# A change to a kernel

A Trainium2 kernel in Tile. Each change is traced through the code before it is run; then its result is given, and at the end why.

## The inputs

From the reference program:

~~~python
D_MODEL = 1024
BATCH = 1
SEQ = 512
DEPTH = 1
N_META = 16
EPS = 1e-6
DA_HEADS = 4
DA_HEAD_DIM = 64
DA_V_DIM = 2 * DA_HEAD_DIM
DA_WIDTH = DA_HEADS * DA_V_DIM
ROPE_THETA = 500000.0
ROPE_DIM = DA_HEAD_DIM // 4
Q_BLOCK = 128
GLA_HEADS = 4
GLA_DK = 64
GLA_DV = 128
GLA_WIDTH = GLA_HEADS * GLA_DV
GLA_GATE_RANK = 16
GLA_TAU = 16.0
GLA_CHUNK = 64
MIX_WIDTH = DA_WIDTH + GLA_WIDTH
IN_SIZES = (DA_HEADS * 2 * DA_HEAD_DIM, DA_HEADS * 2 * DA_HEAD_DIM, DA_WIDTH, GLA_HEADS * GLA_DK, GLA_HEADS * GLA_DK, GLA_WIDTH, GLA_WIDTH, GLA_GATE_RANK, GLA_GATE_RANK)
IN_WIDTH = sum(IN_SIZES)
PEER_HEADS = 8
PEER_NKEYS = 128
PEER_EXPERTS = PEER_NKEYS * PEER_NKEYS
PEER_KEY_DIM = 128
PEER_TOPK = 16
PEER_BLOCK = 256
kernel_name = 'hymba_diffattn_gla_peer_encoder'
_drawn_inputs = setup_inputs
def setup_inputs(seed: int = 0) -> dict:
    key = jax.random.key(seed)
    ks = jax.random.split(key, 24)
    nrm = lambda k, shape, s: jax.random.normal(k, shape, jnp.float32) * s
    gain = lambda k, shape: 1.0 + 0.02 * jax.random.normal(k, shape, jnp.float32)
    return {
        'x': nrm(ks[0], (BATCH, SEQ, D_MODEL), 1.0),
        'meta_tokens': nrm(ks[1], (N_META, D_MODEL), 1.0),
        'ln1_w': gain(ks[2], (DEPTH, D_MODEL)),
        'w_in': nrm(ks[3], (DEPTH, D_MODEL, IN_WIDTH), D_MODEL ** -0.5),
        'da_lambda_q1': nrm(ks[4], (DEPTH, DA_HEAD_DIM), 0.1),
        'da_lambda_k1': nrm(ks[5], (DEPTH, DA_HEAD_DIM), 0.1),
        'da_lambda_q2': nrm(ks[6], (DEPTH, DA_HEAD_DIM), 0.1),
        'da_lambda_k2': nrm(ks[7], (DEPTH, DA_HEAD_DIM), 0.1),
        'da_subln_w': gain(ks[8], (DEPTH, DA_V_DIM)),
        'gla_gate_w2_f': nrm(ks[9], (DEPTH, GLA_GATE_RANK, GLA_HEADS * GLA_DK), GLA_GATE_RANK ** -0.5),
        'gla_gate_b_f': nrm(ks[10], (DEPTH, GLA_HEADS * GLA_DK), 0.1),
        'gla_gate_w2_b': nrm(ks[11], (DEPTH, GLA_GATE_RANK, GLA_HEADS * GLA_DK), GLA_GATE_RANK ** -0.5),
        'gla_gate_b_b': nrm(ks[12], (DEPTH, GLA_HEADS * GLA_DK), 0.1),
        'gla_norm_w': gain(ks[13], (DEPTH, GLA_DV)),
        'w_out': nrm(ks[14], (DEPTH, MIX_WIDTH, D_MODEL), MIX_WIDTH ** -0.5),
        'ln2_w': gain(ks[15], (DEPTH, D_MODEL)),
        'peer_w_q': nrm(ks[16], (DEPTH, D_MODEL, PEER_HEADS * 2 * PEER_KEY_DIM), D_MODEL ** -0.5),
        'peer_sub_keys': nrm(ks[17], (DEPTH, PEER_HEADS, 2, PEER_NKEYS, PEER_KEY_DIM), PEER_KEY_DIM ** -0.5),
        'peer_u': nrm(ks[18], (DEPTH, PEER_EXPERTS, D_MODEL), D_MODEL ** -0.5),
        'peer_v': nrm(ks[19], (DEPTH, PEER_EXPERTS, D_MODEL), PEER_HEADS ** -0.5),
        'final_norm_w': gain(ks[20], (D_MODEL,)),
    }
def setup_inputs(seed=0):
    import zlib
    import numpy as np
    out = dict(_drawn_inputs(seed))
    spreads = {}
    factors = {'da_subln_w': 31.382,
     'gla_gate_b_f': 2.972,
     'gla_gate_b_b': 3.164,
     'gla_norm_w': 44.652,
     'final_norm_w': 25.839,
     'ln2_w': 18.465}
    for name, (base, spread) in spreads.items():
        noise = np.random.default_rng([zlib.crc32(name.encode()), seed]).standard_normal(out[name].shape)
        drawn = base * np.exp(spread * noise) if base else spread * noise
        out[name] = jnp.asarray(drawn.astype(out[name].dtype))
    for name, factor in factors.items():
        out[name] = (out[name] * factor).astype(out[name].dtype)
    return out
~~~

## The kernel

This version passes the check below. Parts that the changes do not touch are left out, as marked.

~~~python
import math
from contextlib import ExitStack
import numpy as np
import concourse.bass as bass
import concourse.tile as tile
from concourse import mybir
F32 = mybir.dt.float32
F32R = mybir.dt.float32r
F16 = mybir.dt.float16
BF = mybir.dt.bfloat16
I32 = mybir.dt.int32
I16 = mybir.dt.int16
U32 = mybir.dt.uint32
AF = mybir.ActivationFunctionType
ALU = mybir.AluOpType
AX = mybir.AxisListType
ORDER_DEP = mybir.DependencyInfo(mybir.DependencyClass.NoSync, mybir.DependencyReason.DATA)
SYNC = mybir.DependencyInfo(mybir.DependencyClass.Sync, mybir.DependencyReason.DATA)
PSUM = bass.MemoryType.PSUM
DRAM = bass.MemoryType.DRAM
P = 128
D = 1024
KD = D // P
T = 512
NT = T // P
NM = 16
TM = T + NM
EPS = 1e-6
H = 4
LAM0 = 0.2
PH = 8
NK = 128
TOPK = 16
NE = NK * NK
LEVELS = [64, 32, 16, 8, 4, 2, 1]
ND = T - P
GS = 2.0 ** 14
SB = 3
AHEAD = 2
LAG = 3
GP = 0
GS0 = 12
C1 = 3.0
WB = 4
WL = 1
SC = 16
TK = 1, 1, 1, 1
RB = 2
PT = {'gemm': 'g', 'half': 'g', 'meta': 'p', 'fin': 'p', 'gate': 'p', 'pair': 'a', 'kn': 'a', 'state': 'a', 'go': 'a', 'wo': 'g', 'hs': 'a', 'nat': 'a'}
TBUF = {'e': 3, 'g': 6, 'q': 4, 'x': 2}
TMAP = {'aT': 'g', 'dg': 'g', 'dy': 'g', 'ef': 'e', 'garr': 'g', 'go': 'q', 'gy': 'q', 'kn': 'g', 'lga': 'g', 'lgm': 'g', 'pr': 'e', 'qx': 'g', 'rdst': 'x', 'rraw': 'q', 'rsh': 'q', 'rss': 'q', 'sT': 'g', 'sil': 'x', 'sq': 'g', 'sql': 'g', 'w2': 'g', 'xT': 'e', 'xr': 'g', 'zT': 'g'}
GA = 4
NSTG = 2
ET = 4
RI = 100
VS = 4
VR = 5
VG = 6
RA = 0.4
RV = 0.85
RUV = 2.75
LA = 56
NCAND = 80
TCA = {'schedule_with_timeline_sim': True}
ORDER = 'GGGxGGGGGGGkGGggvgqggukugguqugguuukuvgqgukqgwuwuuuwwwuuuww'
ATAG = 'a'
BTAG = '-p'
BL = 32
OB = 8
QI = 2
DN = 3
VL = 2
DM = 4
PF = 3, 13, 2
PG = 33, 49, 1
PU = 100
def _emit(ctx, tc, I, out):
    nc = tc.nc
    cst = ctx.enter_context(tc.tile_pool(name="cst", bufs=1))
    stm = ctx.enter_context(tc.tile_pool(name="stm", bufs=3))
    big = ctx.enter_context(tc.tile_pool(name="big", bufs=1))
    drm = ctx.enter_context(tc.tile_pool(name="drm", bufs=1, space=DRAM))
    psum = {}
    def bank(shape=(P, 512), tag="a"):
        pool, bufs = psum[tag]
        return pool.tile(list(shape), F32, name="bank" + tag, tag="bank" + tag, bufs=bufs)
    def load_c(name, shape, dt=F32):
        t_ = cst.tile(list(shape), dt, name=name)
        nc.sync.dma_start(out=t_, in_=I[name])
        return t_
    def load_b(name, n):
        t_ = cst.tile([P, n], F32, name=name)
        nc.sync.dma_start(out=t_, in_=I[name].to_broadcast([P, n]))
        return t_
    def fetch(src):
        raw = stm.tile([P, 1024], F32, name="raw", tag="raw", bufs=RB)
        nc.sync.dma_start(out=raw, in_=src)
        return raw
    def stream(src, bufs=SB, eng=None, raw=None):
        raw = fetch(src) if raw is None else raw
        hi = stm.tile([P, 1024], F32R, name="hi", tag="hi", bufs=bufs)
        nc.scalar.copy(hi, raw)
        lo = stm.tile([P, 1024], F32R, name="lo", tag="lo", bufs=bufs)
        (eng or nc.vector).tensor_sub(lo, raw, hi.bitcast(F32))
        return hi, lo
    plan, ready = [], []
    def nxt():
        while plan and len(ready) < AHEAD + 1:
            ready.append(stream(*plan.pop(0)))
        return ready.pop(0)
    def mm3(o, ah, al, bh, bl, start, stop):
        nc.tensor.matmul(o, lhsT=ah, rhs=bh, start=start, stop=False)
        nc.tensor.matmul(o, lhsT=ah, rhs=bl, start=False, stop=False)
        return nc.tensor.matmul(o, lhsT=al, rhs=bh, start=False, stop=stop)
    last = [None]
    def split(hi, lo, src, eng=None):
        last[0] = nc.scalar.copy(hi, src).ins.name
        (eng or nc.vector).tensor_sub(lo, src, hi.bitcast(F32))
    def rstd(dst, ss, n):
        ln = nc.scalar.activation(dst, ss, AF.Ln, scale=1.0 / n, bias=eps[:dst.shape[0]])
        nc.scalar.activation(dst, dst, AF.Exp, scale=-0.5)
        nc.vector.tensor_scalar(ss, ss, 1.0 / n, EPS, op0=ALU.mult, op1=ALU.add)
        nc.vector.tensor_mul(ss, ss, dst)
        nc.vector.scalar_tensor_tensor(ss, ss, -0.5, dst, op0=ALU.mult, op1=ALU.mult)
        nc.vector.scalar_tensor_tensor(dst, ss, 1.5, dst, op0=ALU.add, op1=ALU.mult)
        return ln.ins
    nc.scalar.preload_act_table_set("natural_log_exp_and_others")
    ident = cst.tile([P, P], F32, name="ident")
    eps = cst.tile([P, 1], F32, name="eps")
    nc.vector.memset(eps, EPS)
    hn0 = cst.tile([P, D], F32, name="hn0")
    acc0 = cst.tile([P, D], F32, name="acc0")
    ln2 = cst.tile([P, KD], F32, name="ln2")
    hrs = cst.tile([P, NT], F32, name="hrs")
    hrow = cst.tile([P, T], F32, name="hrow")
    io16 = cst.tile([P, TOPK], F32, name="io16")
    def half(name, tag, j, n):
        return big.tile([P, KD // 2, n], F32R, name=f"{name}{j}", tag=f"{tag}{j}")
    def halves(name, tag, n):
        ts = [half(name, tag, j, n) for j in range(2)]
        return lambda k: ts[k // 4][:, k % 4, :]
    act_hi, act_lo = halves("act_hi", "hi", TM), halves("act_lo", "lo", TM)
    hT_d = drm.tile([P, KD, ND], F32, name="hT_d")
    W_d = drm.tile([P, ND // BL, NK, BL], F32, name="W_d")
    A_d = drm.tile([P, NK, ND], F32, name="A_d")
    front = ExitStack()
    psf = ctx.enter_context(tc.tile_pool(name="psf", bufs=1, space=PSUM))
    psum.update(a=(psf, 4), g=(psf, 2), p=(psf, 2))
    f1 = front.enter_context(tc.tile_pool(name="f1", bufs=1))
    f2 = front.enter_context(tc.tile_pool(name="f2", bufs=2))
    def tz(name, shape, dt=F32):
        tag = "t" + TMAP[name]
        return f2.tile(list(shape), dt, name=name, tag=tag, bufs=TBUF[TMAP[name]])
    def fx(name, shape, tag, dt=F32):
        return f1.tile(list(shape), dt, name=name, tag=tag)
    def top16(a, ai, sc):
        nc.vector.max(a[:, 0:8], sc)
        nc.vector.max_index(ai[:, 0:8], a[:, 0:8], sc)
        nc.vector.match_replace(sc, a[:, 0:8], sc, -3.0e38)
        nc.vector.max(a[:, 8:16], sc)
        nc.vector.max_index(ai[:, 8:16], a[:, 8:16], sc)
    def topk2(a, b, sm, cand, tf, eq, zs):
        ts_ = tsv[:, b, 2 * a:2 * a + 2].rearrange("p t h c r -> p (t h) c r")
        ti_ = tiv[:, b, 2 * a:2 * a + 2].rearrange("p t h c r -> p (t h) c r")
        nc.vector.tensor_copy(tf, ti_)
        nc.vector.tensor_add(cand[:, :, 0:16], ts_[:, :, 1, :], ts_[:, :, 0, 0:1].to_broadcast([P, PH, 16]))
        nc.vector.tensor_add(cand[:, :, 16:72].rearrange("p h (a b) -> p h a b", b=8),
                             ts_[:, :, 1, None, 0:8].to_broadcast([P, PH, 7, 8]),
                             ts_[:, :, 0, 1:8, None].to_broadcast([P, PH, 7, 8]))
        nc.vector.tensor_add(cand[:, :, 72:80], ts_[:, :, 0, 8:16], ts_[:, :, 1, 0:1].to_broadcast([P, PH, 8]))
        bsv = sm("bsv")
        bp = sm("bp", U32)
        for h in range(PH):
            top16(bsv[:, h, :], bp[:, h, :], cand[:, h, :])
            if h % 4 == 3:
                yield
        gate = sm("gate")
        nc.vector.tensor_sub(gate, bsv, bsv[:, :, 0:1].to_broadcast([P, PH, TOPK]))
        g4 = gate.rearrange("p (t h) r -> p t (h r)", h=4)
        nc.vector.tensor_mul(g4, g4, hrs[:, 2 * a:2 * a + 2, None].to_broadcast([P, 2, 4 * TOPK]))
        nc.scalar.activation(gate, gate, AF.Exp)
        nc.vector.tensor_reduce(zs, gate, axis=AX.X, op=ALU.add)
        nc.vector.reciprocal(zs, zs)
        def th(v):
            return v.rearrange("p (t h) r -> p t h r", h=4)
        def dst(j):
            return sel[:, j, 2 * a:2 * a + 2, 4 * b:4 * b + 4, :]
        nc.vector.tensor_mul(dst(0), th(gate), th(zs[:, :, None].to_broadcast([P, PH, TOPK])))
        row = sm("row", U32)
        nc.vector.tensor_scalar(row, bp, 3, None, op0=ALU.logical_shift_right)
        nc.vector.tensor_scalar(bp, bp, 7, None, op0=ALU.bitwise_and)
        rf = sm("rf")
        cf = sm("cf")
        nc.vector.tensor_copy(rf, row)
        nc.vector.tensor_copy(cf, bp)
        t9 = sm("t9")
        nc.vector.scalar_tensor_tensor(t9, rf, 9.0, cf, op0=ALU.is_equal, op1=ALU.mult)
        t1 = sm("bsv")
        nc.vector.tensor_scalar(t1, rf, 1.0, 8.0, op0=ALU.is_equal, op1=ALU.mult)
        nc.vector.tensor_add(cf, cf, t1)
        nc.vector.tensor_sub(cf, cf, t9)
        nc.vector.tensor_scalar(rf, rf, -1.0, 0.0, op0=ALU.add, op1=ALU.max)
        nc.vector.tensor_add(rf, rf, t9)
        yield
        for j, pos in enumerate((rf, cf)):
            nc.vector.tensor_tensor(eq, pos[:, :, :, None].to_broadcast([P, PH, TOPK, TOPK]),
                                    io16[:, None, None, :].to_broadcast([P, PH, TOPK, TOPK]), op=ALU.is_equal)
            nc.vector.tensor_mul(eq, eq, tf[:, :, j, None, :].to_broadcast([P, PH, TOPK, TOPK]))
            nc.vector.tensor_add(eq[:, :, :, :8], eq[:, :, :, :8], eq[:, :, :, 8:])
            nc.vector.tensor_add(eq[:, :, :, :4], eq[:, :, :, :4], eq[:, :, :, 4:8])
            nc.vector.tensor_add(eq[:, :, :, :2], eq[:, :, :, :2], eq[:, :, :, 2:4])
            nc.vector.tensor_add(dst(1 + j), th(eq[:, :, :, 0]), th(eq[:, :, :, 1]))
            yield
    anchors = []
    GB = 32
    def gather(src, hk):
        r = gat[0]()
        g = nc.gpsimd.indirect_dma_start(out=r, out_offset=None, in_=src,
                                         in_offset=bass.IndirectOffsetOnAxis(ap=idx[:, hk:hk + 1], axis=0))
        if len(anchors) > 2:
            tc.add_manual_dep(g.ins, anchors[-3], SYNC, reason="pace")
        return r
    pend = []
    lag = [LAG]
    def use():
        half, hk, r = pend.pop(0)
        if half:
            nc.vector.scalar_tensor_tensor(acc0, r, sact[:, hk:hk + 1], acc0, op0=ALU.mult, op1=ALU.add)
            return
        nc.vector.tensor_tensor_reduce(r, r, hn0, scale=1.0, scalar=0.0, op0=ALU.mult, op1=ALU.add,
                                       accum_out=sact[:, hk:hk + 1])
        if hk % GB == GB - 1:
            w = slice(hk + 1 - GB, hk + 1)
            nc.scalar.activation(sact[:, w], sact[:, w], AF.Gelu)
            nc.vector.tensor_mul(sact[:, w], sact[:, w], gate0.rearrange("p h r -> p (h r)")[:, w])
    def flush():
        while pend:
            use()
    def sparse():
        for half in range(2):
            for hk in range(NK):
                if len(pend) > lag[0]:
                    use()
                pend.append((half, hk, gather(I["uv"[half]], hk)))
                yield
        flush()
    plan += [(I["win_n"][c],) for c in (4, 5)] + [(I["win_z"],)] + [(I["win_t"][c],) for c in (8, 10)]
    cnt = dict.fromkeys("vkqgGxuw", 0)
    for step in ORDER + "w" * (KD - ORDER.count("w")):
        n = cnt[step]
        cnt[step] += 1
        if step == "v":
            plan += [(I["win_n"][c],) for c in (2 * n, 2 * n + 1)]
        elif step in "kq":
            plan += [(I["win_t"][n + 4 * "kq".index(step)],)]
        elif step == "x":
            plan += [(I["win_t"][c],) for c in (9, 11)]
        elif step == "G" and n == 7:
            plan += [(I["win_n"][c],) for c in (8, 9)]
# ... lines 260 to 264 left out
    plan += [(I["wq"][c],) for c in range(16)]
    plan[:] = [(p_[0], SB, nc.gpsimd if PF[0] <= i < PF[1] and i % PF[2] == 0 or PG[0] <= i < PG[1] and i % PG[2] == 0 else None) for i, p_ in enumerate(plan)]
    ln1 = f1.tile([P, KD], F32, name="ln1")
    xT = [tz("xT", [P, 2, TM]) for _ in range(KD // 2)]
# ... lines 269 to 281 left out
    rsn = f1.tile([P, NT + 1], F32, name="rsn")
    nrs = f1.tile([P, NT + 1], F32, name="nrs")
    rsb = hn0[:, :TM]
    ss = f1.tile([P, NT + 1], F32, name="ss")
# ... lines 286 to 293 left out
    am = f1.tile([P, KD, 2, NM], F32R, name="am")
# ... lines 295 to 297 left out
    for t in range(NT + 1):
        r = P if t < NT else 2 * NM
        xt = xin[t // 2][:, t % 2, :] if t < NT else xin[2]
        nc.scalar.activation(xt[:r], xt[:r], AF.Square, accum_out=ss[:r, t:t + 1])
    rstd(rsn, ss, D)
    nc.vector.tensor_scalar(nrs, rsn, -1.0, None, op0=ALU.mult)
    def row_scale():
# ... lines 305 to 307 left out
        dm = f2.tile([NM, NM], F32, name="dm")
# ... lines 309 to 317 left out
    nc.sync.dma_start(out=ln2, in_=I["ln2"])
    nc.sync.dma_start(out=io16, in_=I["iota"][:, :TOPK].to_broadcast([P, TOPK]))
    ropc = fx("ropc", [P, TM], "ropc")
    nc.sync.dma_start(out=ropc, in_=I["ropc"])
# ... lines 322 to 325 left out
    def gemm_t(meta):
        hi, lo = nxt()
        hi = hi.rearrange("p (k m) -> p k m", m=P)
        lo = lo.rearrange("p (k m) -> p k m", m=P)
        res = []
        for w in ((slice(0, TM // 2), slice(TM // 2, TM)) if meta else (slice(0, T),)):
            b = bank(tag=PT["gemm"])[:, :w.stop - w.start]
            for k in range(KD):
                mm3(b, hi[:, k, :], lo[:, k, :], act_hi(k)[:, w], act_lo(k)[:, w], k == 0, k == KD - 1)
            res.append((w, b))
        return res
    def proj_rope(c, meta):
        n = TM if meta else T
        raw = tz("rraw", [P, TM])
        dst = tz("rdst", [P, TM])
        for w, b in gemm_t(meta):
            nc.scalar.copy(raw[:, w], b)
        rr = rrs[c % 2]
        for d in range(0, P, 64):
            nc.sync.dma_start(out=rr[d:d + 8, :n], in_=raw[d + 8:d + 16, :n])
            nc.sync.dma_start(out=rr[d + 8:d + 16, :n], in_=raw[d:d + 8, :n])
        nc.vector.tensor_mul(dst[:, :n], rr[:, :n], rops[:, :n])
        nc.gpsimd.tensor_mul(raw[:, :n], raw[:, :n], ropc[:, :n])
        nc.vector.tensor_add(dst[:, :n], dst[:, :n], raw[:, :n])
        st_ = [f2.tile([P, T], F32R, name=f"st{'qk'[meta]}{j}") for j in range(2)]
        lo = f2.tile([P, T], F32R, name="stl") if meta else tz("sql", [P, T], F32R)
        for j in range(2):
            r, x = slice(64 * j, 64 * j + 64), slice(64 - 64 * j, 128 - 64 * j)
            nc.scalar.copy(st_[j][r], dst[r, :T])
            nc.gpsimd.tensor_sub(lo[r], dst[r, :T], st_[j][r].bitcast(F32))
            nc.sync.dma_start(out=st_[j][x].bitcast(F32), in_=(st_[j] if meta else lo)[r].bitcast(F32))
        return dst, st_, lo
    def proj_mm(b, t, k, hi, lo):
        if t < NT:
            cols = slice(t * P, t * P + P)
            mm3(b[:, :256], act_hi(k)[:, cols], act_lo(k)[:, cols], hi, lo, k == 0, k == KD - 1)
            return
        for j, w_ in enumerate((hi, lo)):
            nc.tensor.matmul(b[:2 * NM, :256], lhsT=am[:, k].rearrange("p j m -> p (j m)"), rhs=w_, start=(k + j == 0),
                             stop=(k + j == KD))
    def proj_half(c0, n, evac):
        parts = [nxt() for c in range(2)]
        for t in range(n):
            r = P if t < NT else 2 * NM
            b = bank(tag=PT["half"])
            for k in range(KD):
                hi, lo = parts[k // 4]
                w = slice((k % 4) * 256, (k % 4) * 256 + 256)
                proj_mm(b, t, k, hi[:, w], lo[:, w])
            evac(t, r, b[:r, :256])
    lam4 = fx("lam4", [P, 4, 64], "S0")
    nc.sync.dma_start(out=lam4.rearrange("p a b -> p (a b)"), in_=I["lam"].to_broadcast([P, 256]))
    lsum = f1.tile([P, 2], F32, name="lsum")
    ljunk = fx("ljunk", [P, 64], "S1")
    for j in range(2):
        nc.vector.tensor_tensor_reduce(ljunk, lam4[:, 2 * j, :], lam4[:, 2 * j + 1, :], scale=1.0, scalar=0.0,
                                       op0=ALU.mult, op1=ALU.add, accum_out=lsum[:, j:j + 1])
    nc.scalar.activation(lsum, lsum, AF.Exp)
    nlam = f1.tile([P, 1], F32, name="nlam")
    nc.vector.tensor_sub(nlam, lsum[:, 1:2], lsum[:, 0:1])
    nc.vector.tensor_scalar(nlam, nlam, -LAM0, None, op0=ALU.add)
    subw = acc0[:, D - 2 * NM * KD - P:D - 2 * NM * KD]
    nc.sync.dma_start(out=subw, in_=I["subln"].to_broadcast([P, P]))
    nc.vector.tensor_scalar(subw, subw, 1.0 - LAM0, None, op0=ALU.mult)
    glan = f1.tile([P, P], F32, name="glan")
    nc.sync.dma_start(out=glan, in_=I["glan"].to_broadcast([P, P]))
    mixa = fx("mixa", [P, 4, T], "mixa")
    mixb = fx("mixb", [P, 4, T], "mixb")
    smeta = f1.tile([P, H, NT, 2, NM], F32, name="smeta")
    mxm = f1.tile([P, H, NT, 2], F32, name="mxm")
    def proj_k(h):
        dst, ks, kl = proj_rope(h, True)
        kb = f2.tile([P, 2 * NM], F32, name="kb")
        nc.gpsimd.memset(kb, 0.0)
        for c in range(2):
            nc.gpsimd.tensor_copy(kb[64 * c:64 * c + 64, c * NM:c * NM + NM], dst[64 * c:64 * c + 64, T:])
        return ks, kl, kb
    def proj_q(h, kb):
        dst, qs_, _ = proj_rope(4 + h, False)
        b = bank(tag=PT["meta"])
        nc.tensor.matmul(b[:2 * NM], lhsT=kb, rhs=dst[:, :T], start=True, stop=True)
        sT = tz("sT", [2 * NM, T])
        nc.scalar.copy(sT, b[:2 * NM])
# ... lines 409 to 412 left out
        nc.scalar.copy(smeta[:, h], b)
        nc.vector.tensor_reduce(mxm[:, h], smeta[:, h], axis=AX.X, op=ALU.max)
        nc.vector.tensor_scalar(mxm[:, h], mxm[:, h], -0.125, None, op0=ALU.mult)
        return qs_
    def attn_unit(qt, h, da, tag="a", tot="-"):
# ... lines 418 to 425 left out
        mx = f2.tile([P, 2], F32, name="mx", bufs=4)
        for c in range(2):
            nc.vector.tensor_reduce(mx[:, c:c + 1], s[c], axis=AX.X, op=ALU.max)
        nb = f2.tile([P, 2], F32, name="nb", bufs=4)
        nc.vector.scalar_tensor_tensor(nb, mx, -0.125, mxm[:, h, qt], op0=ALU.mult, op1=ALU.min)
        pr = tz("pr", [P, 2, TM + NM])
        z = f2.tile([P, 4], F32, name="zz", bufs=4)
        for c in range(2):
            nc.scalar.activation(pr[:, c, :T], s[c], AF.Exp, bias=nb[:, c:c + 1], scale=0.125,
                                 accum_out=z[:, c:c + 1])
            nc.scalar.activation(pr[:, c, T:].rearrange("p (j m) -> p j m", j=2), sm[:, c, None, :].to_broadcast([P, 2, NM]), AF.Exp, bias=nb[:, c:c + 1], scale=0.125,
                                 accum_out=z[:, 2 + c:3 + c])
        zt = f2.tile([P, 2], F32, name="zt", bufs=4)
        nc.vector.scalar_tensor_tensor(zt, z[:, 2:4], 0.5, z[:, 0:2], op0=ALU.mult, op1=ALU.add)
        rz = f2.tile([P, 2], F32, name="rz", bufs=4)
        nc.vector.reciprocal(rz, zt)
        sf = f2.tile([P, 1], F32, name="sf", bufs=4)
        nc.vector.scalar_tensor_tensor(sf, zt[:, 0:1], nlam, rz[:, 1:2], op0=ALU.mult, op1=ALU.mult)
        nc.vector.scalar_tensor_tensor(pr[:, 0, :], pr[:, 1, :], sf, pr[:, 0, :], op0=ALU.mult, op1=ALU.add)
        bt, bo = s if tot == "-" else (bank(tag=tot), bank(tag=tot))
        bt = bt.rearrange("p (t n) -> p t n", n=P)
        btm, bo = bo[:, :P], bo[:, P:2 * P]
# ... lines 448 to 451 left out
        aTm = f2.tile([2 * NM, P], F32, name="aTm", bufs=2)
        nc.scalar.copy(aT, bt)
        nc.vector.tensor_copy(aTm, btm[:2 * NM, :P])
        for t in range(NT + 1):
            nc.tensor.matmul(bo, lhsT=aT[:, t, :] if t < NT else aTm, rhs=vN[t][:P if t < NT else 2 * NM, h * P:(h + 1) * P],
                             start=(t == 0), stop=(t == NT))
        nc.scalar.activation(da[:, qt, :], bo, AF.Copy, scale=rz[:, 0:1])
    def attn_fin(h, da):
        ss = f2.tile([P, NT], F32, name="ss4a")
        y = tz("dy", [P, NT, P])
        for t in range(NT):
            nc.vector.tensor_tensor_reduce(y[:, t, :], da[:, t, :], da[:, t, :], scale=1.0, scalar=0.0,
                                           op0=ALU.mult, op1=ALU.add, accum_out=ss[:, t:t + 1])
        rs = f2.tile([P, NT], F32, name="rs4a")
        rstd(rs, ss, P)
# ... lines 467 to 475 left out
    gb = f1.tile([P, 4], F32, name="gb")
# ... lines 477 to 479 left out
    ones = f1.tile([P, P + 1], F32, name="ones")
    nc.vector.memset(ones, 1.0)
    def proj_gv(pair):
        gv = fx(f"gv{pair}", [P, NT + 1, 256], "gvs")
        def ev(t, r, b):
            nc.scalar.activation(gv[:r, t, :], b, AF.Copy, scale=rsn[:r, t:t + 1])
# ... lines 486 to 495 left out
        for t in range(NT + 1):
            r = P if t < NT else 2 * NM
            ev(t, r, bs[t][:r, :256])
        return gv
# ... lines 500 to 510 left out
    def proj_g(c, meta, scale, name):
        o = f1.tile([P, TM if meta else T], F32, name=name)
        for w, b in gemm_t(meta):
            nc.vector.scalar_tensor_tensor(o[:, w], b, scale, rsb[:, w], op0=ALU.mult, op1=ALU.mult)
        return o
# ... lines 516 to 519 left out
    def proj_gr(pair):
        gr = fx(f"gr{pair}", [P, NT, 256], "grs")
        def ev(t, r, b):
            e = tz("sil", [P, 2, 256])
            nc.scalar.activation(e[:, 0], b, AF.Exp, scale=nrs[:, t:t + 1])
            nc.scalar.activation(e[:, 1], b, AF.Copy, scale=nrs[:, t:t + 1])
            y = gr[:, t, :]
            nc.scalar.activation(y, e[:, 0], AF.Ln, bias=1.0)
            nc.scalar.activation(y, y, AF.Exp, scale=-1.0)
            nc.vector.tensor_scalar(e[:, 0], e[:, 0], 1.0, 1.0e30, op0=ALU.add, op1=ALU.min)
            nc.vector.tensor_mul(e[:, 0], e[:, 0], y)
            nc.vector.scalar_tensor_tensor(e[:, 0], e[:, 0], -2.0, y, op0=ALU.add, op1=ALU.mult)
            nc.vector.tensor_mul(e[:, 1], e[:, 0], e[:, 1])
            nc.gpsimd.tensor_mul(gr[:, t, :].rearrange("p (h v) -> p h v", h=2),
                                 e[:, 1].rearrange("p (h v) -> p h v", h=2), glan[:, None, :].to_broadcast([P, 2, P]))
        proj_half(8 + 2 * pair, NT, ev)
        return gr
    def log_gate(dr, pair, n0, n1, garr):
        n = n1 - n0
        b = bank(tag=PT["gate"])
        nc.tensor.matmul(b[:, :n], lhsT=w2[:, dr * 256 + pair * P:dr * 256 + pair * P + P], rhs=zT[:, n0:n1],
                         start=True, stop=True)
        bias = gb[:, dr * 2 + pair:dr * 2 + pair + 1]
        a = tz("lga", [P, T])
        nc.scalar.activation(a[:, :n], b[:, :n], AF.Abs, bias=bias)
        nc.scalar.activation(a[:, :n], a[:, :n], AF.Exp, scale=-1.0)
        nc.scalar.activation(a[:, :n], a[:, :n], AF.Ln, bias=1.0)
        m = tz("lgm", [P, T])
        nc.vector.tensor_scalar(m[:, :n], b[:, :n], bias, 0.0, op0=ALU.add, op1=ALU.min)
        c = max(1, n // P)
        w = n // c
# ... lines 551 to 553 left out
    def gla_pair(pair):
        pre = []
        for dr in range(2):
            g = tz("garr", [P, 4, P + 1])
            log_gate(dr, pair, 0, T, g)
            pf = f1.tile([P, 4, P + 1], F32, name=f"pre{dr}")
            for c in range(4):
                nc.vector.tensor_tensor_scan(pf[:, c, :], ones, g[:, c, :], 0.0, op0=ALU.mult, op1=ALU.add)
            pre.append(pf)
        Fi, Bi = pre
        gm = f2.tile([P, 1, NM + 1], F32, name="gm")
        log_gate(0, pair, T, TM, gm)
        Fm = f2.tile([P, NM + 1], F32, name="Fm")
        nc.vector.tensor_tensor_scan(Fm, ones[:, :NM + 1], gm[:, 0, :], 0.0, op0=ALU.mult, op1=ALU.add)
        AT = [fx(f"AT{hh}", [P, 4, P], f"AT{hh}") for hh in range(2)]
        def pairmm(q_, k_, hh):
            rows = slice(64 * hh, 64 * hh + 64)
            b = bank((P, 4, P), tag=PT["pair"])
            for c in range(4):
                cs = slice(c * P, (c + 1) * P)
                nc.tensor.matmul(b[:, c, :], lhsT=k_[rows, cs], rhs=q_[rows, cs], start=True, stop=True)
            return b
# ... lines 576 to 578 left out
        for li, s in enumerate(LEVELS):
            ef = tz("ef", [P, 2, T])
            nb = P // (2 * s)
            E = ef[:, 0, :].rearrange("p (c b w s) -> p c b w s", c=4, b=nb, w=2)
# ... lines 583 to 585 left out
            sh = [P, 4, nb, s]
            fm = vf[:, :, :, 0, s - 1:s].to_broadcast(sh)
            bm_ = vb[:, :, :, 1, 0:1].to_broadcast(sh)
            nc.vector.tensor_sub(E[:, :, :, 1, :], vf[:, :, :, 1, :], fm)
            nc.vector.tensor_sub(E[:, :, :, 0, :], bm_, vb[:, :, :, 0, :])
            nc.gpsimd.tensor_sub(Fv[:, :, :, 0, :], fm, vf[:, :, :, 0, :])
            nc.gpsimd.tensor_sub(Fv[:, :, :, 1, :], vb[:, :, :, 1, :], bm_)
            nc.scalar.activation(ef, ef, AF.Exp, scale=1.0 / 16.0)
            nc.vector.tensor_mul(ef[:, 0, :], ef[:, 0, :], gq[pair])
            nc.vector.tensor_mul(ef[:, 1, :], ef[:, 1, :], gk[pair][:, :T])
            for hh in range(2):
                b = pairmm(ef[:, 0, :], ef[:, 1, :], hh)
                nc.vector.copy_predicated(AT[hh], msk[:, li, None, :].to_broadcast([P, 4, P]), b)
            yield
        gv = proj_gv(pair) if pair else gv0
        gr = proj_gr(pair)
        yield
        qx, st = [], []
        for dr in range(2):
            A = pre[dr]
            ef = tz("ef", [P, 2, T])
            E = ef[:, 0, :].rearrange("p (c w) -> p c w", c=4)
            Fv = ef[:, 1, :].rearrange("p (c w) -> p c w", c=4)
            tot = A[:, :, P:].to_broadcast([P, 4, P])
            if dr == 0:
                nc.scalar.activation(E, A[:, :, 1:], AF.Exp, scale=1.0 / 16.0)
                nc.vector.tensor_sub(Fv, tot, A[:, :, 1:])
                nc.scalar.activation(Fv, Fv, AF.Exp, scale=1.0 / 16.0)
            else:
                nc.scalar.activation(Fv, A[:, :, :P], AF.Exp, scale=1.0 / 16.0)
                nc.vector.tensor_sub(E, tot, A[:, :, :P])
                nc.scalar.activation(E, E, AF.Exp, scale=1.0 / 16.0)
            dt = f2.tile([P, 4], F32, name="dtot")
            nc.scalar.activation(dt, A[:, :, P], AF.Exp, scale=1.0 / 16.0)
            q_ = tz("qx", [P, T])
            nc.vector.tensor_mul(q_, ef[:, 0, :], gq[pair])
# ... lines 622 to 628 left out
            S = fx(f"S{dr}", [P, 4, P], f"S{dr}")
            if dr == 0:
                em = f2.tile([P, 2, NM], F32, name="em")
                mb = [P, 2, NM]
                nc.vector.tensor_sub(em, Fm[:, None, NM:].to_broadcast(mb), Fm[:, None, 1:].to_broadcast(mb))
                nc.scalar.activation(em, em, AF.Exp, scale=1.0 / 16.0)
                nc.vector.tensor_mul(em, em, gk[pair][:, None, T:].to_broadcast(mb))
                bm2 = bank(tag=PT["state"])
                nc.tensor.transpose(out=bm2[:2 * NM, :P], in_=em.rearrange("p j m -> p (j m)"), identity=ident)
                kmn = f2.tile([2 * NM, P], F32, name="kmn")
# ... lines 639 to 644 left out
                order = [(0, 1), (1, 2), (2, 3)]
            else:
                order = [(3, 2), (2, 1), (1, 0)]
            for n_, (c, c1) in enumerate(order):
                b = bank(tag=PT["state"])
                nc.tensor.matmul(b[:, :256], lhsT=kn[:, c, :], rhs=gv[:, c, :], start=True, stop=True)
                for hh in range(2):
                    r = slice(64 * hh, 64 * hh + 64)
                    if dr == 1 and n_ == 0:
                        nc.vector.tensor_copy(S[r, c1, :], b[r, hh * P:hh * P + P])
                    else:
                        nc.vector.scalar_tensor_tensor(S[r, c1, :], S[r, c, :], dt[r, c:c + 1],
                                                       b[r, hh * P:hh * P + P], op0=ALU.mult, op1=ALU.add)
            st.append(S)
            yield
        for hh in range(2):
            h = pair * 2 + hh
# ... lines 662 to 673 left out
            ss = f2.tile([P, 4], F32, name="ss4")
            for c in range(4):
                nc.vector.tensor_tensor_reduce(y[:, c, :], go[:, c, :], go[:, c, :], scale=1.0, scalar=0.0,
                                               op0=ALU.mult, op1=ALU.add, accum_out=ss[:, c:c + 1])
            rs = f2.tile([P, 4], F32, name="rs4")
            rstd(rs, ss, P)
# ... lines 680 to 685 left out
            nc.scalar.copy(mixb[:, h, :], b.rearrange("p c n -> p (c n)"))
            yield
    vN = [f1.tile([P, 512], F32, name=f"vN{t}") for t in range(NT + 1)]
    def proj_v(hf):
        def evv(t, r, b):
            nc.scalar.activation(vN[t][:r, hf * 256:hf * 256 + 256], b, AF.Copy, scale=rsn[:r, t:t + 1])
        proj_half(2 * hf, NT + 1, evv)
# ... lines 693 to 695 left out
    def wo_pass(c, ks):
        if c % 2 == 0:
            wos[:] = nxt()
        b = bank(tag=PT["wo"])
        for j in range(4):
            w = slice(((c % 2) * 4 + j) * P, ((c % 2) * 4 + j + 1) * P)
            k = ks + j
            mm3(b, wos[0][:, w], wos[1][:, w], mix_hi[0](k), mix_lo[0](k), j == 0, j == 3)
        return b
    def wo_first(c):
        if c == 0:
            mix_hi.append(halves("mix_hi", "hi", T))
            mix_lo.append(halves("mix_lo", "lo", T))
            for k in range(4):
                split(mix_hi[0](4 + k), mix_lo[0](4 + k), mixb[:, k, :])
        xr = tz("xr", [P, T])
        nc.sync.dma_start(out=xr, in_=I["xT"][:, c, :T])
        b = wo_pass(c, 4)
        hc = fx(f"hT{c}", [P, T], ptag[c])
        nc.vector.tensor_add(hc, xr, b)
        hT.append(hc)
    qkv, kps, da = [], [], None
    cnt = dict.fromkeys("vkqgGxuw", 0)
    for step in ORDER:
# ... lines 720 to 737 left out
        else:
            if n % NT == 0:
                da = f2.tile([P, NT, P], F32, name="da")
# ... lines 741 to 748 left out
    def hg_split(c):
        j = c // 4
        if c % 4 == 0:
            hg[j] = [half(n, n[-2:], 1 - j, T) for n in ("hg_hi", "hg_lo")]
        hi, lo = (x[:, c % 4, :] for x in hg[j])
        nc.scalar.activation(hi, hT[c], AF.Copy, scale=ln2[:, c:c + 1])
        nc.vector.scalar_tensor_tensor(lo, hT[c], ln2[:, c:c + 1], hi.bitcast(F32), op0=ALU.mult, op1=ALU.subtract)
    def wo_post(c, b):
        hc = hT[c]
        nc.vector.tensor_add(hc, hc, b)
        if c < 4:
            hg_split(c)
        nc.sync.dma_start(out=hT_d[:, c, :], in_=hc[:, P:])
        sq = tz("sq", [P, T])
        nc.scalar.activation(sq, hc, AF.Square)
        if c == 0:
            sqs.append(sq)
        else:
            nc.gpsimd.tensor_add(sqs[0], sqs[0], sq)
    prev = None
# ... lines 769 to 774 left out
    for c in range(4, KD):
        hg_split(c)
    nc.sync.dma_start(out=hn0, in_=I["ln2r"].to_broadcast([P, D]))
    for hf in range(2):
        b = bank((P, 4, P), tag=PT["nat"])
# ... lines 780 to 785 left out
    hss = f1.tile([P, NT], F32, name="hss")
# ... lines 787 to 795 left out
    def hn_hi(k):
        return hg[k // 4][0][:, k % 4, :]
    def hn_lo(k):
        return hg[k // 4][1][:, k % 4, :]
    front.close()
    w1 = ctx.enter_context(tc.tile_pool(name="w1", bufs=1))
    sel = w1.tile([P, 3, NT, PH, TOPK], F32, name="sel")
    gate0 = sel[:, 0, 0]
    idx = w1.tile([P, NK], I32, name="idx")
    sact = w1.tile([P, NK], F32, name="sact")
    w2p = ctx.enter_context(tc.tile_pool(name="w2p", bufs=2))
    mid = ExitStack()
    tk1 = mid.enter_context(tc.tile_pool(name="tk1", bufs=1))
    tk2 = mid.enter_context(tc.tile_pool(name="tk2", bufs=2))
    qst = ExitStack()
    qs = qst.enter_context(tc.tile_pool(name="qs", bufs=1))
    keys = qs.tile([P, 2 * PH, NK], F32, name="keys")
    nc.sync.dma_start(out=keys, in_=I["keys"])
    tsv = tk1.tile([P, 2, NT, 4, 2, TOPK], F32, name="tsv")
    tiv = tk1.tile([P, 2, NT, 4, 2, TOPK], U32, name="tiv")
    gat = [lambda: tk1.tile([P, D], F32, name="gat", tag="gat", bufs=GA)]
    def topk2w(a, b):
        def sm(name, dt=F32):
            return tk2.tile([P, PH, TOPK], dt, name="sm_" + name)
        return topk2(a, b, sm, tk2.tile([P, PH, NCAND], F32, name="cand"), tk2.tile([P, PH, 2, TOPK], BF, name="tf"),
                     tk1.tile([P, PH, TOPK, TOPK], BF, name="eq", tag="gat", bufs=GA), tk2.tile([P, PH], F32, name="zs"))
    un_hi = w1.tile([P, KD, ND], F32R, name="un_hi")
    un_lo = w1.tile([P, KD, ND], F32R, name="un_lo")
    for k in range(KD):
        hk = qs.tile([P, ND], F32, name="hk", bufs=2)
# ... lines 826 to 829 left out
    for hp in range(2 * PH):
# ... lines 831 to 837 left out
        pq = qs.tile([P, T], F32, name="pq", bufs=2)
# ... lines 839 to 842 left out
        sc = qs.tile([P, NT, NK], F32, name="sc", bufs=SC)
# ... lines 844 to 854 left out
    wk = mid.enter_context(tc.tile_pool(name="wk", bufs=1))
    wk2 = mid.enter_context(tc.tile_pool(name="wk2", bufs=2))
    ioh = wk.tile([P, NK, QI], F16, name="ioh")
    iof = wk.tile([P, NK], F32, name="iof")
    nc.sync.dma_start(out=iof, in_=I["iota"].to_broadcast([P, NK]))
    nc.vector.tensor_copy(ioh, iof[:, :, None].to_broadcast([P, NK, QI]))
    sp = sparse()
    def residual(c2):
        hr = vp.tile([P, 2, ND], F32, name="hr", tag="vraw", bufs=VR)
        nc.sync.dma_start(out=hr, in_=hT_d[:, 2 * c2:2 * c2 + 2, :])
        for cc in range(2):
            c = 2 * c2 + cc
            for t in range(NT - 1):
                nc.tensor.matmul(vacc[t][c // 4][:, (c % 4) * P:(c % 4 + 1) * P], lhsT=hr[:, cc, t * P:(t + 1) * P],
                                 rhs=ident, start=False, stop=False, skip_group_check=True)
    def wbuild():
        for tk in tks:
            for _ in tk:
                yield 3.0
        nc.vector.scalar_tensor_tensor(idx, sel[:, 1, 0].rearrange("p h r -> p (h r)"), float(NK),
                                       sel[:, 2, 0].rearrange("p h r -> p (h r)"), op0=ALU.mult, op1=ALU.add)
        yield C1
        cur = {}
        def prep(t, m0):
            if m0 == 0:
# ... lines 880 to 882 left out
                gT = wk2.tile([P, P], F32, name="gT")
                nc.scalar.activation(gT, tr[:, 0, :], AF.Copy, scale=GS)
                iT = wk2.tile([P, 2, P], F16, name="iT")
                nc.scalar.copy(iT, tr[:, 1:3, :])
                gh = wk2.tile([P, P], F16, name="gh")
                nc.vector.tensor_copy(gh, gT)
                gl = wk2.tile([P, P], F16, name="gl")
# ... lines 890 to 893 left out
            def tok(v):
                return v[:, m0:m0 + OB].rearrange("p (g q) -> p g q", q=QI)[:, :, None, :].to_broadcast(sh)
            oh = big.tile([P, 4] + sh[1:], F16, name="oh", tag=("hi0", "hi1", "lo0", "lo1")[(t * P + m0) // OB % WB])
            o12, ol, od = oh[:, :2], oh[:, 2], oh[:, 3]
            for j in range(2):
                nc.vector.tensor_tensor(o12[:, j], tok(iT[:, j]), ioh[:, None, :, :].to_broadcast(sh), op=ALU.is_equal)
            nc.vector.tensor_mul(ol, o12[:, 0], tok(gl))
            if m0 // OB % DM < DN:
                nc.vector.tensor_mul(od, o12[:, 0], tok(gh))
            else:
                for m in range(OB):
                    nc.scalar.activation(od[:, m // QI, :, m % QI], o12[:, 0, m // QI, :, m % QI], AF.Copy,
                                         scale=gT[:, m0 + m:m0 + m + 1])
            return o12, ol, od
        steps = [(t, m0) for t in range(1, NT) for m0 in range(0, P, OB)]
        prs = []
        for n, (t, m0) in enumerate(steps):
            if (t, m0) == (1, P - OB * (WL + 1)):
                for ab in late:
                    for _ in topk2w(*ab):
                        yield 4.0
            while len(prs) <= WL and n + len(prs) < len(steps):
                prs.append(prep(*steps[n + len(prs)]))
            o12, ol, od = prs.pop(0)
            q0 = m0 % BL
            if q0 == 0:
                stg = wk.tile([P, NK, BL], F32, name="stg", bufs=NSTG)
            for g_ in range(OB // 4):
                b = bank((P, 4, NK))
                for q2 in range(4):
                    m_ = divmod(4 * g_ + q2, QI)
                    w_ = o12[:, 1, m_[0], :, m_[1]]
                    nc.tensor.matmul(b[:, q2, :], lhsT=w_, rhs=od[:, m_[0], :, m_[1]], start=True, stop=False)
                    nc.tensor.matmul(b[:, q2, :], lhsT=w_, rhs=ol[:, m_[0], :, m_[1]], start=False, stop=True)
                qq = q0 + 4 * g_
                nc.scalar.activation(stg[:, :, qq:qq + 4].rearrange("p i n -> p n i"), b, AF.Copy, scale=1.0 / GS)
            if q0 + OB == BL:
                nc.sync.dma_start(out=W_d[:, ((t - 1) * P + m0) // BL], in_=stg)
            yield 2.2
    U, V = {}, {}
    gelus = []
    def u_split(i):
        if i < NK and i not in U:
            U[i] = stream(I["uT"][i], eng=nc.gpsimd if i < LA and i % PU != PU - 1 else None)
    def v_split(i):
        if i < NK and i not in V:
            raw = vp.tile([P, 1024], F32, name="vraw", tag="vraw", bufs=VR)
            nc.sync.dma_start(out=raw, in_=I["v"][i * P:(i + 1) * P, :])
            vhl = big.tile([P, 2, 1024], F32R, name="vhl", tag=("hi0", "hi1", "lo0")[i % 3])
            V[i] = vhl[:, 0, :], vhl[:, 1, :]
            split(V[i][0], V[i][1], raw)
    def u_tile(i, spill):
        u_split(i)
        uh, ul = U.pop(i)
        uh = uh.rearrange("p (k m) -> p k m", m=P)
        ul = ul.rearrange("p (k m) -> p k m", m=P)
        b = bank(tag="g")
        for k in range(KD):
            m = mm3(b[:, :ND], uh[:, k, :], ul[:, k, :], un_hi[:, k, :], un_lo[:, k, :], k == 0, k == KD - 1)
        if spill:
            anchors.append(m.ins.name)
        act = w1.tile([P, ND], F32, name="act", bufs=3)
        gelus.append(nc.scalar.activation(act, b[:, :ND], AF.Gelu).ins.name)
        if spill:
            nc.scalar.dma_start(out=A_d[:, i, :], in_=act)
        return act
    WI = 4
    vacc, tail = [], []
    def v_tile(i, act, wt):
        gs_ = w2p.tile([P, ND], F32, name="gs_", tag="p2k", bufs=4)
        nc.vector.tensor_mul(gs_.rearrange("p (b n) -> p b n", n=BL), act.rearrange("p (b n) -> p b n", n=BL), wt)
        gh_ = w2p.tile([P, ND], F32R, name="gh_", bufs=max(2, VL))
        gl_ = w2p.tile([P, ND], F32R, name="gl_", bufs=max(2, VL))
        v_split(i)
        split(gh_, gl_, gs_)
        tail.append((i, gh_, gl_) + V.pop(i))
        if NK - VL <= i < NK - 1:
            return
        m = None
        for t in range(NT - 1):
            tc_ = slice(t * P, (t + 1) * P)
            for j, gh_, gl_, vh, vl in tail:
                for dh in range(2):
                    dc = slice(dh * 512, dh * 512 + 512)
                    o = vacc[t][dh]
                    m0 = nc.tensor.matmul(o, lhsT=gh_[:, tc_], rhs=vh[:, dc], start=(j == 0), stop=False, skip_group_check=True)
                    if m and i == NK - 1:
                        tc.add_manual_dep(m0.ins, m.ins.name, ORDER_DEP, reason="order")
                    nc.tensor.matmul(o, lhsT=gh_[:, tc_], rhs=vl[:, dc], start=False, stop=False, skip_group_check=True)
                    m = nc.tensor.matmul(o, lhsT=gl_[:, tc_], rhs=vh[:, dc], start=False, stop=(j == NK - 1), skip_group_check=True)
        tail.clear()
        anchors.append(m.ins.name)
    credit = [0.0]
    def pull(n):
        credit[0] += n
        while credit[0] >= 1.0:
            credit[0] -= 1.0
            next(sp, None)
    def v_init():
        flush()
        mid.close()
        vp_ = ctx.enter_context(tc.tile_pool(name="vp", bufs=1))
        gat[0] = lambda: vp_.tile([P, D], F32, name="gat", tag="gat", bufs=VG)
        lag[0] = VG - 1
        vacc.extend([bank(tag="aap"[t]) for _ in range(2)] for t in range(NT - 1))
        return vp_
    WA = {}
    def w_load(b):
        if b * WI < NK and b not in WA:
            wa = vp.tile([P, 2, WI, ND], F32, name="wa", bufs=3)
            wt = wa[:, 0].rearrange("p w n -> p (w n)").rearrange("p (b w n) -> p b w n", w=WI, n=BL)
            nc.sync.dma_start(out=wt, in_=W_d[:, :, b * WI:b * WI + WI, :])
            if b * WI < LA:
                nc.sync.dma_start(out=wa[:, 1], in_=A_d[:, b * WI:b * WI + WI, :])
            WA[b] = wt, wa[:, 1]
# ... lines 1009 to 1012 left out
    u_split(1)
    for i in range(LA):
        u_tile(i, True)
        u_split(i + 2)
        while done < total * (i + 1) / (LA - ET - 1):
            c = next(wb, None)
            if c is None:
                break
            done += c
        if i == LA - ET:
            for _ in wb:
                pass
# ... lines 1025 to 1027 left out
            w_load(0)
        if GS0 <= i < LA - ET - GP:
            pull(RA)
    acts = {}
    for i in range(NK):
        if i % WI == 0:
            w_load(i // WI)
            w_load(i // WI + 1)
        if i >= LA - 3:
            u_split(i + 3)
        if LA - 1 <= i < NK - 1:
            acts[i + 1] = u_tile(i + 1, False)
        wt, sa = WA[i // WI]
        v_tile(i, acts.pop(i) if i >= LA else sa[:, i % WI, :], wt[:, :, i % WI, :])
        v_split(i + 2)
        if RI <= i < RI + KD // 2:
            residual(i - RI)
        if i >= VS:
            pull(RV if i < LA else RUV)
    for _ in sp:
        pass
    fnw = vp.tile([P, D], F32, name="fnw", tag="gat", bufs=VG)
    nc.sync.dma_start(out=fnw, in_=I["fnw"].to_broadcast([P, D]))
    def finish(t, src):
        o = vp.tile([P, D], F32, name="fo", tag="gat", bufs=VG)
        jk = vp.tile([P, D], F32, name="fj", tag="vraw", bufs=VR)
        ss = w2p.tile([P, 2], F32, name="fss", bufs=NT)
# ... lines 1055 to 1059 left out
        rs = w2p.tile([P, 1], F32, name="frs", bufs=NT)
        nc.vector.tensor_add(ss[:, 0:1], ss[:, 0:1], ss[:, 1:2])
        tc.add_manual_dep(rstd(rs, ss[:, 0:1], D), pre.ins.name, ORDER_DEP, reason="table")
# ... lines 1063 to 1068 left out
    tc.add_manual_dep(pre.ins, last[0], SYNC, reason="table")
# ... lines 1070 to 1076 left out
    def tcols(c0, n=P):
        return w[:, c0:c0 + n].reshape(KD, P, n).transpose(1, 0, 2)
# ... lines 1079 to 1138 left out
def kernel(**inputs):
    import concourse.bacc as bacc
    from concourse.bass_utils import run_bass_kernel_spmd
    arrays = _lay(inputs)
    nc = bacc.Bacc("TRN2", target_bir_lowering=False, num_devices=1)
    I = {k: nc.dram_tensor(k, v.shape, mybir.dt.from_np(v.dtype), kind="ExternalInput").ap() for k, v in arrays.items()}
    out = nc.dram_tensor("out", (T, D), F32, kind="ExternalOutput").ap()
    with tile.TileContext(nc, **TCA) as tc, ExitStack() as ctx:
        _emit(ctx, tc, I, out)
    r = run_bass_kernel_spmd(nc, [arrays], core_ids=[0])
    return r.results[0]["out"].reshape(1, T, D)
~~~

## The check

Each version is built for the chip and then run in the instruction-level simulator with its race detector on. The run must end, and the outputs must be finite and agree with the reference within bounds. A version can fail by a data race, a semaphore race, a deadlock, NaN or inf, wrong values, a read of memory that it has not written, or a refusal by the build. The simulator fills memory that was never written with NaN and refuses most reads of bytes that still belong to an earlier tile. Tile gives a tile its slot at its first write; tiles of one tag take their slots in the order in which the code first writes them, while other ready work may be reordered; a deadlock over slots is found when the kernel is built.

## Change 1, to the kernel above

~~~diff
--- before.py
+++ after.py
@@ -51,7 +51,7 @@
 TMAP = {'aT': 'g', 'dg': 'g', 'dy': 'g', 'ef': 'e', 'garr': 'g', 'go': 'q', 'gy': 'q', 'kn': 'g', 'lga': 'g', 'lgm': 'g', 'pr': 'e', 'qx': 'g', 'rdst': 'x', 'rraw': 'q', 'rsh': 'q', 'rss': 'q', 'sT': 'g', 'sil': 'x', 'sq': 'g', 'sql': 'g', 'w2': 'g', 'xT': 'e', 'xr': 'g', 'zT': 'g'}
 GA = 4
 NSTG = 2
-ET = 4
+ET = 6
 RI = 100
 VS = 4
 VR = 5
@@ -59,7 +59,7 @@
 RA = 0.4
 RV = 0.85
 RUV = 2.75
-LA = 56
+LA = 60
 NCAND = 80
 TCA = {'schedule_with_timeline_sim': True}
 ORDER = 'GGGxGGGGGGGkGGggvgqggukugguqugguuukuvgqgukqgwuwuuuwwwuuuww'
@@ -178,14 +178,10 @@
         nc.vector.tensor_sub(gate, bsv, bsv[:, :, 0:1].to_broadcast([P, PH, TOPK]))
         g4 = gate.rearrange("p (t h) r -> p t (h r)", h=4)
         nc.vector.tensor_mul(g4, g4, hrs[:, 2 * a:2 * a + 2, None].to_broadcast([P, 2, 4 * TOPK]))
-        nc.scalar.activation(gate, gate, AF.Exp)
-        nc.vector.tensor_reduce(zs, gate, axis=AX.X, op=ALU.add)
-        nc.vector.reciprocal(zs, zs)
         def th(v):
             return v.rearrange("p (t h) r -> p t h r", h=4)
         def dst(j):
             return sel[:, j, 2 * a:2 * a + 2, 4 * b:4 * b + 4, :]
-        nc.vector.tensor_mul(dst(0), th(gate), th(zs[:, :, None].to_broadcast([P, PH, TOPK])))
         row = sm("row", U32)
         nc.vector.tensor_scalar(row, bp, 3, None, op0=ALU.logical_shift_right)
         nc.vector.tensor_scalar(bp, bp, 7, None, op0=ALU.bitwise_and)
@@ -210,7 +206,13 @@
             nc.vector.tensor_add(eq[:, :, :, :4], eq[:, :, :, :4], eq[:, :, :, 4:8])
             nc.vector.tensor_add(eq[:, :, :, :2], eq[:, :, :, :2], eq[:, :, :, 2:4])
             nc.vector.tensor_add(dst(1 + j), th(eq[:, :, :, 0]), th(eq[:, :, :, 1]))
-            yield
+            if j == 0:
+                yield
+        nc.scalar.activation(gate, gate, AF.Exp)
+        nc.vector.tensor_reduce(zs, gate, axis=AX.X, op=ALU.add)
+        nc.vector.reciprocal(zs, zs)
+        nc.vector.tensor_mul(dst(0), th(gate), th(zs[:, :, None].to_broadcast([P, PH, TOPK])))
+        yield
     anchors = []
     GB = 32
     def gather(src, hk):
@@ -947,7 +949,7 @@
         uh, ul = U.pop(i)
         uh = uh.rearrange("p (k m) -> p k m", m=P)
         ul = ul.rearrange("p (k m) -> p k m", m=P)
-        b = bank(tag="g")
+        b = bank(tag="ggp"[i % 3] if i < LA - ET else "g")
         for k in range(KD):
             m = mm3(b[:, :ND], uh[:, k, :], ul[:, k, :], un_hi[:, k, :], un_lo[:, k, :], k == 0, k == KD - 1)
         if spill:
~~~

### Trace

1. Hunks in order.
   - `ET` goes from 4 to 6.
   - `LA` goes from 56 to 60. Together these move the phase boundary, the A_d spill range and the `w_load` condition.
   - `topk2` loses Exp, the `zs` sum, reciprocal and `dst(0)` from their place after the `g4` multiply.
   - They return after the j loop. The yield inside the loop stays for j=0 only, and one yield follows `dst(0)`.
   - `u_tile` takes its bank from tag g, g or p by `i % 3` while `i < LA - ET`, else from g.

2. Yields in `topk2`. Before: 2 in the h loop, 1 after `rf`, 2 in the j loop, 5 in all. After: 2 + 1 + 1 + 1, again 5. The charges `yield 3.0` and `yield 4.0` therefore add up as before.

3. Does `gate` survive to its new place? `sm("gate")` is called once per call and has its own name. The second `sm("bsv")` (t1) reuses only tag sm_bsv, and `bsv` is read by the gate subtraction before it. `cf`, `rf`, `eq` and `tf` are other tiles. `zs` is a separate tile, first written now by the reduce. `th` and `dst` are still defined above their uses. Exp is applied once, after the `hrs` scaling. The values are identical.

4. Who reads `sel[:, 0]`? `gate0` is read in `use()` when `hk % GB == GB - 1`, and prep reads it for t = 1..3. `wbuild` exhausts each `tk` before the idx instruction, so `dst(0)` precedes both. Late calls run at (1, 112), step n=14. At n=13 the lookahead holds 13 and 14; step 16 is the first with t=2, and is prepared at n=15. Every reader is traced after the writer.

5. Is `idx` written before the first gather? Pulls begin at i=12; credit 0.4, 0.8, 1.2 gives the first gather at i=14. The target at i=12 is total*13/53. `total` is in the left-out lines 1009 to 1012. Printed charges give 48*2.2 = 105.6 plus 3, plus two early calls at 15 each (assuming these two), 138.6 without the late ones; 13/53 of that is 34, above the 30 after which the idx instruction is issued. The late calls raise it by 40. If total matches those charges, idx comes first; the old divisor 51 moves the target by only 4%.

6. PSUM. Banks: a 4, g 2, p 2, eight in all, no new tag. The new p tile is (P, 512) F32, one 2 KiB bank, and `b[:, :ND]` uses 384 columns. i=0 g, 1 g, 2 p, 5 p, ..., 53 p. i=54 fails `i < 54` and takes g, as do 55..127.

7. Could a p bank collide with `vacc[2]`, which holds both p slots? `v_init` sets `bank(tag="aap"[t])`; its call is not printed, but `vp` is needed by `w_load(0)` at i=54. The first writes of vacc are v_tile(0)'s `start=(j == 0)` matmuls, after `u_tile(59)`. The last u use of p is i=53, read by its Gelu and then released. No later `u_tile` asks for p, so nothing waits behind the long-lived accumulators. The tag of prep's transposes is not visible; a shared p tag would merely rotate with tiles that Gelu frees. Each `mm3` opens with start at k=0, which the Trainium skill's PSUM page says clears the bank's written bits, and no other group is open in that bank.

8. LA=60 and blocks of WI=4: 60/4 = 15 exactly. Blocks 0..14 load A_d, rows 0..59, all spilled by `u_tile(i, True)`. Block 15 starts at 60, where v_tile takes `acts.pop(i)`. acts[60] is made at i=59, acts[127] at i=126. `w_load(0)` at i=54 reads rows 0..3, spilled long before. LA = 58 would have split a block; 60 does not.

9. Stream slots. The first loop ends having split 60 and 61. The second does nothing new at 57 and 58; at 59 it splits 62 before `u_tile(60)` pops. Live: 60, 61, 62, exactly SB=3. Tiles 56..59 now use gpsimd for the SBUF-to-SBUF subtraction, legal there.

10. wbuild drain: at i=52 the target equals total; i=54 runs `for _ in wb: pass`, before vp replaces mid. Pulls stop at i=53.

11. Gather counts: 42*0.4 + 56*0.85 + 68*2.75 is about 251 of 256. The former constants gave about 258. Are five left unissued? `for _ in sp: pass` issues them, and `sparse` ends in `flush()`, so all contributions land. `gather` indexes `anchors[-3]` with plenty of entries, all earlier instructions, so no backward edge arises.

12. Weighing: no fault was found in the printed lines. The riskiest new access is the p bank of `u_tile` beside `vacc[2]`; `if i < LA - ET else "g"` closes it, since vacc is set up at i=54. What remains open is the unseen `total`. The forecast is a pass.

Verdict before the run: it passes the check (chance of passing: 88 in 100).

### Result

The version passed the check.

## Why change 1 passed

A near version produced NaN or inf:

~~~text
NonfiniteError: A_d_82 has 98304 nan elements, 50%
~~~

From that version to this one:

~~~diff
--- before.py
+++ after.py
@@ -60,5 +60,5 @@
 RV = 0.85
 RUV = 2.75
-LA = 58
+LA = 60
 NCAND = 80
 TCA = {'schedule_with_timeline_sim': True}
~~~

The place most easily broken is the A_d spill. The first loop runs `u_tile(i, True)` for i = 0..LA-1, so rows 0..LA-1 of `A_d` are written. `w_load` fetches whole blocks of `WI = 4` rows whenever `b * WI < LA`. The two agree only if LA is a multiple of 4. At 60, block 14 reads rows 56..59, all spilled, and block 15 fails `60 < 60`. At 56 the earlier kernel had block 13 end at row 55.

With `LA = 58`, block 14 still passes `56 < 58` and reads `A_d[:, 56:60]`, but rows 58 and 59 were never spilled. The read is 128 x 4 x 384 = 196608 elements; the two missing rows are 2 x 128 x 384 = 98304, the message's count and its 50%. The only line that differs is `LA`. The rows would not have been used: `acts.pop(i) if i >= LA` takes 58 and 59 from `acts`. The load itself touches unwritten memory, which the simulator fills with NaN. This rule comes from the code and the message.

The trace in hindsight. The forecast was right. Step 8 decided it: it counts "60/4 = 15 exactly" and names the near version's fault, "LA = 58 would have split a block". Recounted: 98304 missing elements at 58, 251.4 gather credits, 138.6 charged without the late calls (two early calls assumed), target total at i=52. Steps 4 and 5 rested on the left-out contents of `tks`, `late` and `total`, and step 7 on the unseen `v_init` call. The pass settles for the simulator the doubt over `total`; it proves nothing further about the chip.

To carry over. When a phase boundary such as `LA` moves, check it against the block size of every load guarded by it: rows written one at a time but read in blocks of `WI` need a boundary divisible by `WI`.
